# A change to a kernel

A Trainium2 kernel in raw Bass. Each change is traced through the code before it is run; then its result is given, and at the end why.

## The inputs

From the reference program:

~~~python
D_MODEL = 1024
BATCH = 1
SEQ = 512
DEPTH = 1
DEC_BATCH = 1
DEC_SEQ = 32
PAST_LEN = 256
CHUNK = 64
Q_BLOCK = 128
HEAD_DIM = 64
N_HEADS_A = 8
N_HEADS_B = 8
WIDTH_A = N_HEADS_A * HEAD_DIM
WIDTH_B = N_HEADS_B * HEAD_DIM
IDX_HEADS = 8
IDX_DIM = 64
TOPK_MAX = 256
ROPE_THETA = 500000.0
EPS = 1e-6
NEG_INF = -1e30
D_IN = 4 * WIDTH_A + IDX_HEADS * IDX_DIM + IDX_DIM + IDX_HEADS + 4 * WIDTH_B + 2 * D_MODEL
kernel_name = "dsa_stickbreaking_gated_hybrid_step"
_drawn_inputs = setup_inputs
def setup_inputs(seed: int = 0) -> dict:
    key = jax.random.key(seed)
    ks = jax.random.split(key, 16)
    nrm = lambda k, shape, scale: jax.random.normal(k, shape, jnp.float32) * scale
    return {
        "x_prompt": nrm(ks[0], (BATCH, SEQ, D_MODEL), 1.0),
        "x_sample": nrm(ks[1], (DEC_BATCH, DEC_SEQ, D_MODEL), 1.0),
        "cache_a_k": nrm(ks[2], (DEPTH, DEC_BATCH, PAST_LEN, N_HEADS_A, HEAD_DIM), 1.0),
        "cache_a_v": nrm(ks[3], (DEPTH, DEC_BATCH, PAST_LEN, N_HEADS_A, HEAD_DIM), 1.0),
        "cache_idx_k": nrm(ks[4], (DEPTH, DEC_BATCH, PAST_LEN, IDX_DIM), 1.0),
        "cache_b_k": nrm(ks[5], (DEPTH, DEC_BATCH, PAST_LEN, N_HEADS_B, HEAD_DIM), 1.0),
        "cache_b_v": nrm(ks[6], (DEPTH, DEC_BATCH, PAST_LEN, N_HEADS_B, HEAD_DIM), 1.0),
        "norm_g": 1.0 + nrm(ks[7], (DEPTH, D_MODEL), 0.02),
        "w_in": nrm(ks[8], (DEPTH, D_MODEL, D_IN), D_MODEL ** -0.5),
        "q_norm_g": 1.0 + nrm(ks[9], (DEPTH, HEAD_DIM), 0.02),
        "k_norm_g": 1.0 + nrm(ks[10], (DEPTH, HEAD_DIM), 0.02),
        "idx_k_norm_g": 1.0 + nrm(ks[11], (DEPTH, IDX_DIM), 0.02),
        "w_a_out": nrm(ks[12], (DEPTH, WIDTH_A, D_MODEL), WIDTH_A ** -0.5),
        "w_b_out": nrm(ks[13], (DEPTH, WIDTH_B, D_MODEL), WIDTH_B ** -0.5),
        "w_o": nrm(ks[14], (DEPTH, D_MODEL, D_MODEL), D_MODEL ** -0.5),
    }
def setup_inputs(seed=0):
    import zlib
    import numpy as np
    out = dict(_drawn_inputs(seed))
    spreads = {}
    factors = {'cache_b_k': 3.033, 'norm_g': 2.844, 'q_norm_g': 8.0, 'idx_k_norm_g': 2.759}
    for name, (base, spread) in spreads.items():
        noise = np.random.default_rng([zlib.crc32(name.encode()), seed]).standard_normal(out[name].shape)
        drawn = base * np.exp(spread * noise) if base else spread * noise
        out[name] = __import__('jax').numpy.asarray(drawn.astype(out[name].dtype))
    for name, factor in factors.items():
        out[name] = (out[name] * factor).astype(out[name].dtype)
    return out
~~~

## The kernel

This version passes the check below. Parts that the changes do not touch are left out, as marked.

~~~python
from contextlib import ExitStack
import numpy as np
import concourse.bass as bass
from concourse import mybir
F32 = mybir.dt.float32
F32R = mybir.dt.float32r
BF16 = mybir.dt.bfloat16
ALU = mybir.AluOpType
ACT = mybir.ActivationFunctionType
AX = mybir.AxisListType
P = 128
D = 1024
KC = D // P
SEQ, DEC, PAST = 512, 32, 256
NT = SEQ + DEC
HALF_NT = NT // 2
H, HD = 8, 64
PAIRS = H // 2
W = H * HD
EC = W // P
# ... lines 21 to 24 left out
KEYS = SEQ + SKEYS
EPS = 1e-6
NEG = -1e30
TAKEN = -3e38
ROT = HD // 4
HR = ROT // 2
UC = 256
TILES = [(0, P), (P, P), (2 * P, P), (3 * P, P), (SEQ, DEC)]
QA, KA, VA, UA, QI = (W * i for i in range(5))
KI = QI + W
WI = KI + HD
QB = WI + H
KB, VB, UB = QB + W, QB + 2 * W, QB + 3 * W
GA = QB + 4 * W
GB = GA + D
KW = HD + H
FIRST = KW + W
# ... lines 42 to 45 left out
KIND = {"vb": "tm", "ka": "tm", "qa": "tm", "va": "tm", "kb": "fm", "qb": "fm", "ub": "fm", "ua": "fm"}
COL = {"vb": VB, "kb": KB, "qb": QB, "ka": KA, "qa": QA, "va": VA, "ua": UA, "ub": UB}
UNITS = [(n, KIND[n[:2]]) for n in ("vb0", "vb1", "ka0", "ka1", "kb0", "kb1", "qb0", "qb1", "ub0", "qa0", "qa1", "ub1",
                                    "ua0", "ua1", "va0", "va1")]
N_PROJ = len(UNITS)
EARLY_GATES = 2
# ... lines 52 to 61 stand in the diff
FIRST_GROUP, LAST_GROUP = {}, {}
for _u in range(GROUPED):
# ... lines 64 to 68 left out
    LAST_GROUP[_u] = len(GROUPS) - 1
def groups_of(*names):
    return [g for n in names for g in range(FIRST_GROUP[U[n]], LAST_GROUP[U[n]] + 1)]
STEPS = [(p, blocks) for p in range(PAIRS) for blocks in ((3,), (2,), (1, 0))]
N_STEPS = len(STEPS) + 1
# ... lines 74 to 79 left out
POST_B = groups_of("va0")
A_FILL = groups_of("va1", "gate0", "gate1")
U_GROUPS = groups_of("ub0", "ub1", "ua0", "ua1")
# ... lines 83 to 102 left out
BANK = []
# ... lines 104 to 106 left out
    elif _g in PRE_B:
        BANK.append((6, 7, 2, 3)[PRE_B.index(_g) % 4])
    elif _g in B_FILL:
        BANK.append((7, 2, 3)[B_FILL.index(_g) % 3])
    elif _g in POST_B:
        BANK.append((7, 6)[POST_B.index(_g) % 2])
    elif _g in A_FILL:
# ... lines 114 to 119 left out
    return sum(1 for k in range(g + 1) if ON_ACT[k] == act)
# ... lines 121 to 124 left out
    return None
def unit_cols(u):
# ... lines 127 to 132 stand in the diff
    return sum(kind != "mix" for _, kind in UNITS[:u])
ITEMS = ([("iq", p) for p in range(PAIRS)] + [("ik", 0), ("is", 0)]
# ... lines 135 to 139 left out
ITEM_BANK = [n % 6 for n in range(len(ITEMS))]
SCORED = [3, 2, 1, "s"]
SUM_FIRST = 6
# ... lines 143 to 149 stand in the diff
          idx_k_norm_g, rope_const, w_units, w_mixes,
          y_fm, new_a_k_p, new_a_v_p, new_idx_k_p, new_b_k_fm, new_b_v_p,
          new_a_k_s, new_a_v_s, new_idx_k_s, new_b_v_s):
    with ExitStack() as ctx:
        place = [(nc.sbuf_base + 63) // 64 * 64]
        def sb_at(name, cols, dt, at):
            return nc.alloc_sbuf_tensor_at(name, [P, cols], dt, offset=at)
        def sb(name, cols, dt=F32):
            at = place[0]
            place[0] += (4 * cols + 31) // 32 * 32
            return sb_at(name, cols, dt, at)
        def sem(name):
            return ctx.enter_context(nc.semaphore(name))
        def by(c, ap):
            return ap.rearrange("p (c n) -> p c n", c=c)
# ... lines 165 to 170 stand in the diff
        vals = by(7, sb("vals", 7 * W)[:, :])
# ... lines 172 to 205 stand in the diff
        nrs = by(5, sb("nrs", 5 * H)[:, :])
        wis = by(5, sb("wis", 5 * H)[:, :])
# ... lines 208 to 228 left out
        ikT = by(2, sb_at("ikT", 2 * KEYS, F32R, at_k)[:, :])
        relus = by(4, wk_flat[:, 0:4 * SEQ])
# ... lines 231 to 249 stand in the diff
        x_in = [sem(f"x_in{c}") for c in range(KC)]
        f_in, x0_in, x_hi0 = sem("f_in"), sem("x0_in"), sem("x_hi0")
        raw_ready = [sem("raw_ready0"), sem("raw_ready1")]
        const_in, cache_i_in, cache_bk_in, cache_bv_in, cache_ak_in, cache_av_in, res_in = (
            sem(n) for n in ("const_in", "cache_i_in", "cache_bk_in", "cache_bv_in", "cache_ak_in", "cache_av_in",
                             "res_in"))
        w_hi, w_lo, const_ready = (sem(n) for n in ("w_hi", "w_lo", "const_ready"))
# ... lines 257 to 263 left out
        sample_rows, group_done, group_act, group_dve = (
            sem(n) for n in ("sample_rows", "group_done", "group_act", "group_dve"))
        kw_tr, kw_out, ki_ss, ki_rs, i_rows = (sem(n) for n in ("kw_tr", "kw_out", "ki_ss", "ki_rs", "i_rows"))
        item_done, item_hi, item_lo, item_out = (sem(n) for n in ("item_done", "item_hi", "item_lo", "item_out"))
# ... lines 268 to 270 left out
        squared, summed_up, rooted, neg_done = (sem(n) for n in ("squared", "summed_up", "rooted", "neg_done"))
        z_begun, z_done, sig_done, scan_done, a_done, at_done, at_out, pv_done, pv_out = (
            sem(n) for n in ("z_begun", "z_done", "sig_done", "scan_done", "a_done", "at_done", "at_out", "pv_done", "pv_out"))
        lg_done, mx_done, e_done, p_done, pt_done, pt_out, av_done, av_out = (
            sem(n) for n in ("lg_done", "mx_done", "e_done", "p_done", "pt_done", "pt_out", "av_done", "av_out"))
# ... lines 276 to 281 stand in the diff
        def wview(buf, uu):
            return by(2 * EC if UNITS[uu][1] == "mix" else KC, buf[:, uu % 2, 0:unit_cols(uu)])
# ... lines 284 to 288 left out
        def halved(h):
            return slice(HALF_NT * h, HALF_NT * (h + 1))
# ... lines 291 to 298 left out
        def group_out_wait(eng, g):
# ... lines 300 to 314 stand in the diff
            sp.dma_start(stage(0)[:, 1 + HALF_NT:FIRST_AT], x_kw_qi[0][:, 1 + HALF_NT:FIRST_AT]).then_inc(x_in[0], 16)
# ... lines 316 to 362 left out
            group_out_wait(sp, LAST_GROUP[U["va1"]])
            sp.dma_start(rows_p(new_a_v_p), vals[:, 0:4, :]).then_inc(st_va, 16)
            sp.dma_start(rows_s(new_a_v_s), vals[0:DEC, 6, :]).then_inc(st_va, 16)
            sp.wait_ge(bias_done, 1)
            for r in range(4):
# ... lines 368 to 375 stand in the diff
                sp.wait_ge(y_out, g + 1)
                sp.dma_start(y_fm[:, e, halved(h)], res[:, e, halved(h)]).then_inc(st_y, 16)
# ... lines 378 to 382 left out
        def _(pe):
# ... lines 384 to 409 left out
            for c in range(1, KC):
# ... lines 411 to 442 left out
                for b in range(2):
                    mm = pe.matmul(ps[0:2 * DEC, 4, :], xst[:, c, :], fpart[b][:, c, KW:FIRST],
                                   start=False, stop=(c == KC - 1 and b == 1))
                mm.then_inc(chunk_done if c < KC - 1 else qi_done, 1)
# ... lines 447 to 453 stand in the diff
                    group_out_wait(pe, bank_before(g))
                bank = ps[:, BANK[g], :]
# ... lines 456 to 628 left out
            def logits(t):
# ... lines 630 to 646 left out
                else:
                    for p in range(PAIRS):
                        for r in range(2):
                            last = pe.matmul(ps[DEC * p:DEC * p + DEC, bank + r, 0:SKEYS], qP[HD * r:HD * r + HD, p, SEQ:NT],
                                             kT[HD * r:HD * r + HD, p, SEQ:KEYS], start=True, stop=True,
                                             skip_group_check=True)
                last.then_inc(lg_done, 1)
# ... lines 654 to 662 stand in the diff
                        for a, b in PASSES:
                            mm = pe.matmul(ps[:, 2 * f + h, 0:HALF_NT], wview(wpart[b], uu)[:, c, P * f:P * f + P],
                                           xpart[a][:, c, halved(h)], start=(k == 0), stop=(k == 23))
                            k += 1
                if halves[-1] == 1:
                    mm.then_inc(gates_done, 1)
# ... lines 669 to 700 left out
            gate(EARLY_GATES, 0, (1,))
            turn(N_STEPS - 1, prob, p_done, pt_out, pt_done)
# ... lines 703 to 746 stand in the diff
            for g in range(3):
                out_group(g, [KC - 1]).then_inc(y_done, 1)
# ... lines 749 to 755 stand in the diff
        @block.scalar
        def _(act):
            chain = [0]
            def link(ins):
                chain[0] += 1
                ins.then_inc(act_chain, 1)
                act.wait_ge(act_chain, chain[0])
            def w_high(name):
                uu = U[name]
# ... lines 765 to 775 stand in the diff
                        act.wait_ge(y_done, 4 * (int(d) + 1))
                n = unit_cols(uu)
                act.activation(whi[:, uu % 2, 0:n], raw[:, uu % 2, 0:n], ACT.Copy).then_inc(w_hi, 1)
# ... lines 779 to 869 left out
            def unit_next(g):
                if g == LAST_GROUP[GROUPS[g][0]]:
                    w_high(UNITS[GROUPS[g][0] + 2][0])
            def filled(g):
                if ON_ACT[g]:
                    evacuate(g)
                elif UNITS[GROUPS[g][0]][0][0] == "u":
                    sigmoid_u(g)
                unit_next(g)
# ... lines 879 to 995 left out
            def exps(t):
# ... lines 997 to 1000 left out
                for r in range(2):
                    for i in step_blocks(t):
                        o, n = (0, SKEYS) if i == "s" else (BLOCK_COL[i], n_keys(i))
                        pr = prob[:, t % 2, r, o:o + n]
                        last = act.activation(pr, pr, ACT.Exp, bias=nmx[:, k:k + 1], accum_out=esum[:, k:k + 1])
# ... lines 1006 to 1020 stand in the diff
                    if ON_ACT[g]:
                        evacuate(g)
            for d in range(TWOS):
# ... lines 1024 to 1033 stand in the diff
                filled_a(d, 0)
                if ago:
                    turned(ago[1], probT, pt_done, av_done, pt_out)
# ... lines 1037 to 1080 stand in the diff
        def _(dve):
            chain = [0]
            def link(ins):
                chain[0] += 1
                ins.then_inc(dve_chain, 1)
# ... lines 1086 to 1092 stand in the diff
            def x_low(c):
                if c == 0:
# ... lines 1095 to 1198 left out
            def evacuate(g):
                uu, (f, h) = GROUPS[g]
                name = UNITS[uu][0]
# ... lines 1202 to 1208 stand in the diff
                    ins = dve.tensor_tensor(su[:, 2 * int(name[2]) + f, halved(h)], bank, silu_tmp, ALU.mult)
                ins.then_inc(group_dve, 1)
            def filled(g):
                if not ON_ACT[g]:
                    evacuate(g)
            def unit_next(g):
                if g is not None and g == LAST_GROUP[GROUPS[g][0]]:
                    w_low(UNITS[GROUPS[g][0] + 2][0])
# ... lines 1217 to 1398 left out
            def normed(t):
# ... lines 1400 to 1403 left out
                for r in range(2):
                    for i in blocks:
                        o, n = (0, SKEYS) if i == "s" else (BLOCK_COL[i], n_keys(i))
                        pr = prob[:, t % 2, r, o:o + n]
# ... lines 1408 to 1428 stand in the diff
                    for g in a_fill(d - 1):
                        unit_next(g)
# ... lines 1431 to 1435 left out
                if d >= 1 and ends_pair(2 * d - 2):
                    weighed((2 * d - 2) // 3, av_done, av_out, 0, suA)
                for g in fill_d[1:2]:
# ... lines 1439 to 1481 stand in the diff
        def _(pool):
            chain = [0]
            def link(ins):
                chain[0] += 1
                ins.then_inc(pool_chain, 1)
                pool.wait_ge(pool_chain, chain[0])
# ... lines 1488 to 1536 left out
            def filled(g):
                name = UNITS[GROUPS[g][0]][0]
                if UNITS[GROUPS[g][0]][1] == "tm" and g == LAST_GROUP[U[name]]:
                    add_sample(name)
# ... lines 1541 to 1551 left out
            for t in range(N_STEPS + 2):
# ... lines 1553 to 1555 left out
                for k in range(2):
# ... lines 1557 to 1564 stand in the diff
         (1, 1, SEQ, H, HD), (1, 1, SEQ, H, HD), (1, 1, SEQ, HD), (P, PAIRS, NT), (1, 1, SEQ, H, HD),
         (1, 1, DEC, H, HD), (1, 1, DEC, H, HD), (1, 1, DEC, HD), (1, 1, DEC, H, HD)]
# ... lines 1567 to 1576 left out
def by_partition(w):
    rows, cols = w.shape
    return w.reshape(rows // P, P, cols).transpose(1, 0, 2)
def laid_out(inputs):
    w_in, w_a, w_b, w_o = (np.asarray(inputs[n])[0] for n in ("w_in", "w_a_out", "w_b_out", "w_o"))
    tokens = np.concatenate([np.asarray(inputs["x_prompt"])[0], np.asarray(inputs["x_sample"])[0]], axis=0)
    gains = np.asarray(inputs["norm_g"]).reshape(D, 1)
    first = np.concatenate([gains, tokens.T, w_in[:, KI:KI + KW], w_in[:, QI:QI + W]], axis=1)
    units = []
    for name, kind in UNITS:
# ... lines 1587 to 1592 stand in the diff
        elif kind == "out":
            c = UC * int(name[3:])
# ... lines 1595 to 1604 left out
def kernel(**inputs):
# ... lines 1606 to 1610 left out
    for name in _INS:
# ... lines 1612 to 1618 left out
        args.append(nc.dram_tensor(f"in_{name}", a.shape, mybir.dt.from_np(a.dtype), kind="ExternalInput").ap())
    for i, shape in enumerate(_OUTS):
        args.append(nc.dram_tensor(f"out_{i}", shape, F32, kind="ExternalOutput").ap())
# ... lines 1622 to 1626 left out
    _, a_k, a_v, i_k, _, b_v, a_k_s, a_v_s, i_k_s, b_v_s = outs
# ... lines 1628 to 1630 left out
~~~

## The check

Each version is built for the chip and then run in the instruction-level simulator with its race detector on. The run must end, and the outputs must be finite and agree with the reference within bounds. A version can fail by a data race, a semaphore race, a deadlock, NaN or inf, wrong values, a read of memory that it has not written, or a refusal by the build. The simulator fills memory that was never written with NaN and refuses most reads of bytes that still belong to an earlier tile.

## Change 1, to the kernel above

~~~diff
--- before.py
+++ after.py
@@ -52,10 +52,9 @@
 UNITS += [(f"gate{d}", "gate") for d in range(EARLY_GATES)]
 GROUPED = len(UNITS)
 UNITS += [("gate2", "gate")]
-for _d in range(D // P):
-    UNITS += [(f"mix{_d}", "mix")]
-    if _d + 3 < D // P:
-        UNITS += [(f"gate{_d + 3}", "gate")]
+FAST = [f"gate{d}" for d in range(3, D // P)]
+UNITS += [(n, "fast") for n in FAST]
+UNITS += [(f"mix{_d}", "mix") for _d in range(D // P)]
 UNITS += [(f"out{_o}", "out") for _o in range(D // UC)]
 U = {name: i for i, (name, _) in enumerate(UNITS)}
 GROUPS = []
@@ -127,6 +126,10 @@
     return 2 * EC * P if UNITS[u][1] == "mix" else KC * UC
 def raw_count(u):
     return 16 * (u // 2 + 1)
+def direct_index(u):
+    return sum(kind != "fast" for _, kind in UNITS[:u])
+def fast_index(u):
+    return sum(kind == "fast" for _, kind in UNITS[:u])
 def sample_units(name):
     return sum(UNITS[v][1] == "tm" for v in range(U[name] + 1))
 def big_index(u):
@@ -143,7 +146,17 @@
 DOTS = [(h, b) for b in SCORED[:3] for h in range(H)] + [(0, "s"), (4, "s")]
 DOT_BANKS = 4
 ROUNDS = {3: TOPK_P // 8, 2: TOPK_P // 8, 1: TOPK_P // 8, "s": TOPK_S // 8}
-MIX_BANK = [4, 4, 4, 4, 4, 4, 0, 4]
+MIX_BANK = [4, 0, 4, 0, 4, 0, 4, 0]
+OUT_BANK = [4, 5, 6, 7, 0, 1, 2, 3]
+FORMS = {"b11": 0, "t1": 1, "t3": 2, "t2": 3, "t4": 4, "b22": 5, "b21": 6}
+QUAD = {"b11": 0, "b12": 1, "b22": 2, "b21": 3}
+PARTS = [("b11",), ("t1", "t3"), ("t2", "t4"), ("b22", "b21")]
+QUARTER = KC * UC // 4
+SLOT = 7 * QUARTER
+PRODUCTS = [("p1", "b11", "x11", "a"), ("p5", "t1", "s1", "b"), ("p6", "t2", "s2", "a"), ("p3", "b22", "s4", "b"),
+            ("p7", "t3", "s3", "a"), ("p2", "b21", "x12", "c"), ("p4", "t4", "x22", "a")]
+AT = {n: k + 1 for k, (n, _, _, _) in enumerate(PRODUCTS)}
+FAST_BANKS = [{"a": 0, "b": 2, "c": 4}, {"a": 1, "b": 3, "c": 5}]
 def n_keys(b):
     return SKEYS if b == "s" else P * (b + 1)
 def build(nc, x_kw_qi, cache_a_k, cache_a_v, cache_idx_k, cache_b_k, cache_b_v, q_norm_g, k_norm_g,
@@ -165,6 +178,7 @@
         xhi = by(KC, sb("xhi", KC * NT, F32R)[:, :])
         xlo = by(KC, sb("xlo", KC * NT, F32R)[:, :])
         raw = by(2, sb("raw", 2 * KC * UC)[:, :])
+        at_whi = place[0]
         whi = by(2, sb("whi", 2 * KC * UC, F32R)[:, :])
         wlo = by(2, sb("wlo", 2 * KC * UC, F32R)[:, :])
         at_v = place[0]
@@ -172,34 +186,36 @@
         at_q = place[0]
         q_flat = sb("q_flat", H * NT)[:, :]
         qP = by(PAIRS, q_flat[:, 0:PAIRS * NT])
-        suA = by(PAIRS, q_flat[:, PAIRS * NT:H * NT])
         at_k = place[0]
         kT = by(PAIRS, sb("kT", PAIRS * KEYS)[:, :])
         at_tm = place[0]
         tm = by(5, sb("tm", 5 * D)[:, :])
+        square = sb("square", W)[:, :]
+        rot = by(2, sb("rot", 2 * 2 * 9 * ROT)[:, :])
+        rB = sb("rB", NT)[:, :]
+        silu_tmp = sb("silu_tmp", HALF_NT)[:, :]
         at_wk = place[0]
         wk_flat = sb("wk", 5 * PACK)[:, :]
         wk = by(5, wk_flat)
         at_o = place[0]
         oT_flat = sb("oT", 2 * PAIRS * NT)[:, :]
         oT = by(2 * PAIRS, oT_flat)
+        suA, suB = oT[:, 0:PAIRS, :], oT[:, PAIRS:2 * PAIRS, :]
+        at_bias = place[0]
         bias = sb("bias", PACK)[:, :]
         bias_s = sb("bias_s", SKEYS)[:, :]
         bias_r = sb("bias_r", SKEYS)[:, :]
         low_part = bias_r[:, 0:UC]
-        square = sb("square", W)[:, :]
-        rot = by(2, sb("rot", 2 * 2 * 9 * ROT)[:, :])
+        xst = by(KC, sb("xst", KC * 2 * DEC, F32R)[:, :])
+        assert place[0] - at_bias >= 4 * PAIRS * NT
         ident = sb("ident", P)[:, :]
-        silu_tmp = sb("silu_tmp", HALF_NT)[:, :]
         ident_b = sb("ident_b", P // 2)[:, :].bitcast(BF16)
         later_s = sb("later_s", DEC // 2)[:, :].bitcast(BF16)
-        xst = by(KC, sb("xst", KC * 2 * DEC, F32R)[:, :])
         rope = by(5, sb("rope", 5 * 32)[:, :])
         gk = by(3, sb("gk", 3 * HD)[:, :])
         xss = sb("xss", 8)[:, :]
         xrs = sb("xrs", 8)[:, :]
         unity = sb("unity", 2)[:, :]
-        rB = sb("rB", NT)[:, :]
         squares = [square, rB[:, 0:W]]
         halves = sb("halves", 5 * H)[:, :]
         nss = by(5, sb("nss", 5 * H)[:, :])
@@ -231,19 +247,35 @@
         sig = wk_flat[:, 0:2048].rearrange("p (d r n) -> p d r n", d=2, r=2)
         rest = wk_flat[:, 2048:4096].rearrange("p (d r n) -> p d r n", d=2, r=2)
         aT = wk_flat[:, 4096:6144].rearrange("p (d r n) -> p d r n", d=2, r=2)
-        suB = oT[:, 0:PAIRS, :]
         start_z = wk_flat[:, 6144:6400].bitcast(BF16)
         later = start_z[:, 3 * P:4 * P]
         prob = wk_flat[:, 0:2048].rearrange("p (d r n) -> p d r n", d=2, r=2)
         probT = wk_flat[:, 2048:4096].rearrange("p (d r n) -> p d r n", d=2, r=2)
-        gring = [by(2, wk_flat[:, c:c + 2 * NT]) for c in (4096, 4096 + 2 * NT, 0)]
-        summed = by(2, wk_flat[:, 2 * NT:4 * NT])
-        ohi = by(2 * PAIRS, sb_at("ohi", 2 * PAIRS * NT, F32R, at_tm)[:, :])
+        v_flat = sb_at("gates_v", 7 * W, F32, at_v)[:, :]
+        gates = ([by(2, wk_flat[:, c:c + 2 * NT]) for c in (4096, 4096 + 2 * NT, 0, 2 * NT, 4 * NT)]
+                 + [by(2, v_flat[:, c:c + 2 * NT]) for c in (0, 2 * NT, 4 * NT)])
+        ohi_a = by(PAIRS, sb_at("ohi_a", PAIRS * NT, F32R, at_tm)[:, :])
+        ohi_b = by(PAIRS, sb_at("ohi_b", PAIRS * NT, F32R, at_bias)[:, :])
         olo = by(2 * PAIRS, sb_at("olo", 2 * PAIRS * NT, F32R, at_o)[:, :])
-        mhi = by(KC, sb_at("mhi", KC * NT, F32R, at_v)[:, :])
-        mlo = by(KC, sb_at("mlo", KC * NT, F32R, at_q + 4 * PAIRS * NT)[:, :])
-        res = by(KC, sb_at("res", KC * NT, F32, at_tm)[:, :])
-        assert at_v + 4 * KC * NT <= at_q + 4 * PAIRS * NT and at_q + 4 * PAIRS * NT + 4 * KC * NT <= at_tm
+        mhi, mlo = xhi, xlo
+        res = by(KC, sb_at("res", KC * NT, F32, at_q)[:, :])
+        half_x = KC // 2 * HALF_NT
+        s_hi, s_lo = {}, {}
+        for k, n in enumerate(("s1", "s2", "s4")):
+            s_hi[n] = by(KC // 2, sb_at(f"{n}_hi", half_x, F32R, at_tm + 8 * k * half_x)[:, :])
+            s_lo[n] = by(KC // 2, sb_at(f"{n}_lo", half_x, F32R, at_tm + 8 * k * half_x + 4 * half_x)[:, :])
+        s_sum = {n: by(KC // 2, sb_at(f"{n}_sum", half_x, F32, at_tm + 8 * k * half_x + 4 * half_x)[:, :])
+                 for k, n in enumerate(("s1", "s2", "s4"))}
+        high_sum = by(KC // 2, sb_at("high_sum", half_x, F32, at_tm)[:, :])
+        assert at_tm + 24 * half_x <= at_wk
+        for n, c, h in (("x11", 0, 0), ("x12", 4, 0), ("s3", 0, 1), ("x22", 4, 1)):
+            s_hi[n] = xhi[:, c:c + KC // 2, HALF_NT * h:HALF_NT * (h + 1)]
+            s_lo[n] = xlo[:, c:c + KC // 2, HALF_NT * h:HALF_NT * (h + 1)]
+        s3_sum = by(KC // 2, v_flat[:, 4 * NT:4 * NT + half_x])
+        slots_hi = [sb_at(f"slot_hi{k}", SLOT, F32R, at)[:, :] for k, at in enumerate((at_q, at_whi))]
+        slots_lo = [sb_at(f"slot_lo{k}", SLOT, F32R, at + 4 * SLOT)[:, :] for k, at in enumerate((at_q, at_whi))]
+        slots_t = [sb_at(f"slot_t{k}", SLOT, F32, at + 4 * SLOT)[:, :] for k, at in enumerate((at_q, at_whi))]
+        assert at_q + 8 * SLOT <= at_tm and at_whi + 8 * SLOT <= at_v
         PS = ctx.enter_context(nc.psum_tensor("PS", [P, 8 * 512], F32))
         ps = by(8, PS[:, :])
         flat = PS[:, :]
@@ -276,6 +308,10 @@
         u_sig, o_hi, o_lo, q_turned = (sem(n) for n in ("u_sig", "o_hi", "o_lo", "q_turned"))
         gates_done, gates_sig, mix_done, mix_used, mixed, m_hi, m_lo = (
             sem(n) for n in ("gates_done", "gates_sig", "mix_done", "mix_used", "mixed", "m_hi", "m_lo"))
+        s_summed, s_high, s_low, s3_summed, s3_high, s3_low = (
+            sem(n) for n in ("s_summed", "s_high", "s_low", "s3_summed", "s3_high", "s3_low"))
+        t_done, f_hi_done, f_lo_done, f_done, f_act, f_dve, f_sig = (
+            sem(n) for n in ("t_done", "f_hi_done", "f_lo_done", "f_done", "f_act", "f_dve", "f_sig"))
         y_done, y_out = sem("y_done"), sem("y_out")
         st_ki, st_kb, st_vb, st_ka, st_va, st_y = (sem(n) for n in ("st_ki", "st_kb", "st_vb", "st_ka", "st_va", "st_y"))
         act_chain, dve_chain, pool_chain = sem("act_chain"), sem("dve_chain"), sem("pool_chain")
@@ -300,15 +336,15 @@
             eng.wait_ge(group_act if ON_ACT[g] else group_dve, outs_by(ON_ACT[g], g))
         def gates_counted(d, f):
             return 2 * (d - EARLY_GATES) + f + 1
-        def gates_sigmoid(d, f):
-            return 2 * d + f + 1
         block = ctx.enter_context(nc.Block())
         @block.sync
         def _(sp):
             def load_unit(name):
                 uu = U[name]
-                if uu >= 2:
-                    sp.wait_ge(w_lo, uu - 1)
+                if uu >= 2 and UNITS[uu - 2][1] == "fast":
+                    sp.wait_ge(f_lo_done, len(PARTS) * (fast_index(uu - 2) + 1))
+                elif uu >= 2:
+                    sp.wait_ge(w_lo, direct_index(uu - 2) + 1)
                 src = w_mixes[int(name[3:])] if UNITS[uu][1] == "mix" else w_units[big_index(uu)]
                 sp.dma_start(raw[:, uu % 2, 0:unit_cols(uu)], src).then_inc(raw_ready[uu % 2], 16)
             sp.dma_start(stage(0)[:, 0:1 + HALF_NT], x_kw_qi[0][:, 0:1 + HALF_NT]).then_inc(x0_in, 16)
@@ -368,8 +404,8 @@
                 sp.dma_start(bias_r[32 * r:32 * r + 32, :], bias_s[0:DEC, :]).then_inc(bias_rep, 16)
             for name, _ in UNITS[U["gate2"]:]:
                 load_unit(name)
-                if name == "out1":
-                    sp.wait_ge(mix_done, D // P)
+                if name == "mix2":
+                    sp.wait_ge(f_done, len(PRODUCTS) * len(FAST))
                     sp.dma_start(res, x_kw_qi.rearrange("c p n -> p c n")[:, :, 1:FIRST_AT]).then_inc(res_in, 16)
             for g in range(2 * KC):
                 e, h = divmod(g, 2)
@@ -447,7 +483,7 @@
             def group(g):
                 uu, part = GROUPS[g]
                 if g == FIRST_GROUP[uu]:
-                    pe.wait_ge(w_lo, uu + 1)
+                    pe.wait_ge(w_lo, direct_index(uu) + 1)
                 if g == PRE_B[2]:
                     pe.wait_ge(relu_done, len(DOTS))
                 if bank_before(g) is not None:
@@ -654,9 +690,7 @@
             def gate(d, f, halves=(0, 1)):
                 uu = U[f"gate{d}"]
                 if f == 0:
-                    pe.wait_ge(w_lo, uu + 1)
-                if d > EARLY_GATES:
-                    pe.wait_ge(gates_sig, gates_sigmoid(d - 1, f))
+                    pe.wait_ge(w_lo, direct_index(uu) + 1)
                 for h in halves:
                     k = 0
                     for c in range(KC):
@@ -703,44 +737,87 @@
             gate(EARLY_GATES, 1, (0,))
             weigh_a(N_STEPS - 1)
             gate(EARLY_GATES, 1, (1,))
-            opart, mpart = (ohi, olo), (mhi, mlo)
+            def weights_of(i, form, part):
+                o = QUARTER * FORMS[form]
+                return by(KC // 2, (slots_hi, slots_lo)[part][i % 2][:, o:o + QUARTER])
+            def fast_gate(i):
+                banks = FAST_BANKS[i % 2]
+                for n, form, block_, b in PRODUCTS:
+                    part = [form in p for p in PARTS].index(True)
+                    pe.wait_ge(f_lo_done, len(PARTS) * i + part + 1)
+                    if n == "p1":
+                        if i >= 2:
+                            pe.wait_ge(f_act, 4 * (i - 2) + 4)
+                        else:
+                            pe.wait_ge(gates_sig, 1)
+                    elif n == "p5":
+                        if i == 0:
+                            pe.wait_ge(s_low, 3)
+                        if i >= 2:
+                            pe.wait_ge(f_dve, 3 * (i - 2) + 1)
+                        else:
+                            pe.wait_ge(gates_sig, 2)
+                    elif n == "p6":
+                        pe.wait_ge(f_act, 4 * i + 1)
+                    elif n == "p3":
+                        pe.wait_ge(f_act, 4 * i + 2)
+                    elif n == "p7":
+                        pe.wait_ge(f_act, 4 * i + 3)
+                        if i == 0:
+                            pe.wait_ge(s3_low, 1)
+                    elif n == "p2":
+                        if i >= 2:
+                            pe.wait_ge(f_dve, 3 * (i - 2) + 3)
+                        else:
+                            pe.wait_ge(pt_out, N_STEPS)
+                    else:
+                        pe.wait_ge(f_dve, 3 * i + 2)
+                    opens = n in ("p1", "p5", "p2")
+                    for c in range(KC // 2):
+                        for k, (a, w) in enumerate(PASSES):
+                            mm = pe.matmul(ps[:, banks[b], 0:HALF_NT], weights_of(i, form, w)[:, c, :],
+                                           (s_hi, s_lo)[a][block_][:, c, :], start=(opens and c + k == 0),
+                                           stop=(c == KC // 2 - 1 and k == 2), skip_group_check=True)
+                    mm.then_inc(f_done, 1)
+            for i in range(len(FAST)):
+                fast_gate(i)
+            mpart = (mhi, mlo)
+            def o_of(part, br, c):
+                return olo[:, PAIRS * br + c, :] if part else (ohi_b if br else ohi_a)[:, c, :]
             def mix(d):
                 uu = U[f"mix{d}"]
-                pe.wait_ge(w_lo, uu + 1)
+                pe.wait_ge(w_lo, direct_index(uu) + 1)
                 if d == 0:
-                    pe.wait_ge(o_lo, 2 * PAIRS + 1)
-                    pe.wait_ge(pt_out, N_STEPS)
-                    group_out_wait(pe, LAST_GROUP[U["gate1"]])
-                elif MIX_BANK[d] == 0:
-                    pe.wait_ge(gates_sig, gates_sigmoid(D // P - 1, 1))
-                else:
-                    pe.wait_ge(mix_used, d if MIX_BANK[d - 1] == 4 else d - 1)
-                for br in range(2):
+                    pe.wait_ge(f_dve, 3 * len(FAST))
+                elif d == 1:
+                    pe.wait_ge(f_act, 4 * len(FAST))
+                else:
+                    pe.wait_ge(mix_used, d - 1)
+                for br in (1, 0):
                     for h in range(2):
                         k = 0
                         for c in range(EC):
+                            if d == 0 and h == 0:
+                                pe.wait_ge(o_lo, PAIRS * (1 - br) + c + 1)
                             for a, b in PASSES:
                                 mm = pe.matmul(ps[:, MIX_BANK[d] + 2 * br + h, 0:HALF_NT],
                                                wview(wpart[b], uu)[:, EC * br + c, :],
-                                               opart[a][:, EC * br + c, halved(h)], start=(k == 0), stop=(k == 11))
+                                               o_of(a, br, c)[:, halved(h)], start=(k == 0), stop=(k == 11))
                                 k += 1
                 mm.then_inc(mix_done, 1)
             for d in range(D // P):
                 mix(d)
-                if d + EARLY_GATES + 1 < D // P:
-                    for f in range(2):
-                        gate(d + EARLY_GATES + 1, f)
             def out_group(g, chunks):
                 e, h = divmod(g, 2)
                 uu = U[f"out{e // 2}"]
                 for c in chunks:
                     for a, b in PASSES:
-                        mm = pe.matmul(ps[:, g % 8, 0:HALF_NT], wview(wpart[b], uu)[:, c, P * (e % 2):P * (e % 2) + P],
+                        mm = pe.matmul(ps[:, OUT_BANK[g % 8], 0:HALF_NT], wview(wpart[b], uu)[:, c, P * (e % 2):P * (e % 2) + P],
                                        mpart[a][:, c, halved(h)], start=(c + a + b == 0), stop=(c == KC - 1 and a == 1))
                 return mm
             pe.wait_ge(mix_used, D // P - 1)
             pe.wait_ge(m_lo, D // P - 1)
-            pe.wait_ge(w_lo, U["out0"] + 1)
+            pe.wait_ge(w_lo, direct_index(U["out0"]) + 1)
             for g in range(3):
                 out_group(g, range(KC - 1))
             pe.wait_ge(m_lo, D // P)
@@ -749,7 +826,7 @@
             pe.wait_ge(mix_used, D // P)
             for g in range(3, 2 * KC):
                 if g % 4 == 0:
-                    pe.wait_ge(w_lo, U[f"out{g // 4}"] + 1)
+                    pe.wait_ge(w_lo, direct_index(U[f"out{g // 4}"]) + 1)
                 if g >= 8:
                     pe.wait_ge(y_out, g - 7)
                 out_group(g, range(KC)).then_inc(y_done, 1)
@@ -765,11 +842,11 @@
                 act.wait_ge(raw_ready[uu % 2], raw_count(uu))
                 if uu >= 2:
                     v = uu - 2
-                    kind, d = UNITS[v][1], UNITS[v][0][4:] if UNITS[v][1] == "gate" else UNITS[v][0][3:]
+                    kind, d = UNITS[v][1], UNITS[v][0][3:]
                     if v < GROUPED:
                         act.wait_ge(group_done, LAST_GROUP[v] + 1)
-                    elif kind == "gate":
-                        act.wait_ge(gates_done, gates_counted(int(d), 1))
+                    elif kind == "fast":
+                        act.wait_ge(f_done, len(PRODUCTS) * (len(FAST) - 1))
                     elif kind == "mix":
                         act.wait_ge(mix_done, int(d) + 1)
                     else:
@@ -1006,15 +1083,20 @@
                         k += 1
                 last.then_inc(e_done, 1)
             def high_b(c):
+                if c == 0:
+                    act.wait_ge(mx_done, N_STEPS)
+                    act.wait_ge(sample_rows, sample_units("va1"))
                 act.wait_ge(pv_out, 5)
-                act.activation(ohi[:, PAIRS + c, :], oT[:, PAIRS + c, :], ACT.Copy).then_inc(o_hi, 1)
+                act.activation(ohi_b[:, c, :], oT[:, PAIRS + c, :], ACT.Copy).then_inc(o_hi, 1)
             def high_a(c):
-                if c < PAIRS:
-                    act.wait_ge(av_out, c + 1)
-                    act.activation(ohi[:, c, 0:SEQ], oT[:, c, 0:SEQ], ACT.Copy).then_inc(o_hi, 1)
-                else:
-                    act.wait_ge(av_out, PAIRS + 1)
-                    act.activation(ohi[:, 0:PAIRS, SEQ:NT], oT[:, 0:PAIRS, SEQ:NT], ACT.Copy).then_inc(o_hi, 1)
+                if c == 0:
+                    act.wait_ge(f_done, len(PRODUCTS) * (len(FAST) - 1) + AT["p7"])
+                act.wait_ge(av_out, PAIRS + 1)
+                act.activation(ohi_a[:, c, :], oT[:, c, :], ACT.Copy).then_inc(o_hi, 1)
+            def sum_high(k):
+                act.wait_ge(s_summed, k + 1)
+                n = ("s1", "s2", "s4")[k]
+                act.activation(s_hi[n], s_sum[n], ACT.Copy).then_inc(s_high, 1)
             act.wait_ge(st_ka, 32)
             def filled_a(d, k):
                 for g in a_fill(d)[k:k + 1]:
@@ -1024,10 +1106,6 @@
                 now, ago = steps_of(d), steps_of(d - 1)
                 if ago:
                     turned(ago[0], probT, pt_done, av_done, pt_out)
-                if d in (1, 2):
-                    high_b(2 * d - 2)
-                if d in (3, 4, 6):
-                    high_a({3: 0, 4: 1, 6: 2}[d])
                 exps(now[0])
                 if d == TWOS - 1:
                     act.activation(top[:, 0, 0:2], unity, ACT.Sigmoid)
@@ -1037,44 +1115,75 @@
                 filled_a(d, 1)
                 if len(now) == 2:
                     exps(now[1])
-                if d in (1, 2):
-                    high_b(2 * d - 1)
                 if d == 0:
                     unit_next(POST_B[-1])
                 for g in a_fill(d):
-                    unit_next(g)
-            high_a(PAIRS - 1)
+                    if g != A_FILL[-1]:
+                        unit_next(g)
+                if d in (3, 4, 5):
+                    sum_high(d - 3)
+            def fast_high(i, part):
+                uu = U[FAST[i]]
+                if part == 0:
+                    act.wait_ge(raw_ready[uu % 2], raw_count(uu))
+                    if i >= 2:
+                        act.wait_ge(f_done, len(PRODUCTS) * (i - 1))
+                    elif i == 1:
+                        act.wait_ge(gates_done, gates_counted(EARLY_GATES, 1))
+                    else:
+                        act.wait_ge(lg_done, N_STEPS)
+                first = PARTS[part][0]
+                o, n = QUARTER * FORMS[first], QUARTER * len(PARTS[part])
+                if first in QUAD:
+                    src = raw[:, uu % 2, QUARTER * QUAD[first]:QUARTER * QUAD[first] + n]
+                else:
+                    act.wait_ge(t_done, 3 * i + (1 if first == "t1" else 3))
+                    src = slots_t[i % 2][:, o:o + n]
+                act.activation(slots_hi[i % 2][:, o:o + n], src, ACT.Copy).then_inc(f_hi_done, 1)
             turned(N_STEPS - 1, probT, pt_done, av_done, pt_out)
-            high_a(PAIRS)
-            for d in range(EARLY_GATES):
-                group_out_wait(act, LAST_GROUP[U[f"gate{d}"]])
-                act.activation(gring[d], gring[d], ACT.Sigmoid).then_inc(gates_sig, 2)
-            def sigmoid_gate(d):
-                if d == EARLY_GATES:
-                    act.wait_ge(pt_done, N_STEPS)
-                else:
-                    act.wait_ge(mixed, d - 2)
-                for f in range(2):
-                    act.wait_ge(gates_done, gates_counted(d, f))
-                    act.activation(by(2, gring[d % 3][:, f, :]), ps[:, 2 * f:2 * f + 2, 0:HALF_NT],
-                                   ACT.Sigmoid).then_inc(gates_sig, 1)
+            fast_high(0, 0)
+            act.wait_ge(pt_done, N_STEPS)
+            act.wait_ge(gates_done, gates_counted(EARLY_GATES, 0))
+            act.activation(by(2, gates[EARLY_GATES][:, 0, :]), ps[:, 0:2, 0:HALF_NT], ACT.Sigmoid).then_inc(gates_sig, 1)
+            for part in range(1, len(PARTS)):
+                fast_high(0, part)
+            act.wait_ge(gates_done, gates_counted(EARLY_GATES, 1))
+            act.activation(by(2, gates[EARLY_GATES][:, 1, :]), ps[:, 2:4, 0:HALF_NT], ACT.Sigmoid).then_inc(gates_sig, 1)
+            act.wait_ge(s3_summed, 1)
+            act.activation(s_hi["s3"], s3_sum, ACT.Copy).then_inc(s3_high, 1)
+            def taken(i, product, f, h):
+                act.wait_ge(f_done, len(PRODUCTS) * i + AT[product])
+                bank = ps[:, FAST_BANKS[i % 2]["b" if product == "p5" else "a"], 0:HALF_NT]
+                act.activation(gates[EARLY_GATES + 1 + i][:, f, halved(h)], bank, ACT.Copy).then_inc(f_act, 1)
+            def next_high(i, part):
+                if i + 1 < len(FAST):
+                    fast_high(i + 1, part)
+                elif part in (1, 3):
+                    w_high(f"mix{part // 2}")
+            for i in range(len(FAST)):
+                taken(i, "p1", 0, 0)
+                next_high(i, 0)
+                taken(i, "p5", 1, 1)
+                next_high(i, 1)
+                taken(i, "p6", 1, 0)
+                next_high(i, 2)
+                if i < PAIRS:
+                    high_b(i)
+                next_high(i, 3)
+                if i == len(FAST) - 1:
+                    for c in range(PAIRS):
+                        high_a(c)
+                taken(i, "p4", 0, 1)
+                if i < EARLY_GATES:
+                    group_out_wait(act, LAST_GROUP[U[f"gate{i}"]])
+                    act.activation(gates[i], gates[i], ACT.Sigmoid).then_inc(gates_sig, 2)
+                act.wait_ge(f_dve, 3 * i + 3)
+                g = gates[EARLY_GATES + 1 + i]
+                act.activation(g, g, ACT.Sigmoid).then_inc(f_sig, 1)
             for d in range(D // P):
-                if d + EARLY_GATES < D // P:
-                    if d + EARLY_GATES + 1 < D // P:
-                        w_high(f"gate{d + EARLY_GATES + 1}")
-                    sigmoid_gate(d + EARLY_GATES)
-                if d == 5:
-                    w_high("mix6")
-                if d == 6:
-                    w_high("out0")
                 act.wait_ge(mixed, d + 1)
-                act.activation(mhi[:, d, :], summed[:, d % 2, :], ACT.Copy).then_inc(m_hi, 1)
-                if d + 1 <= 5:
-                    w_high(f"mix{d + 1}")
-                elif d == 5:
-                    w_high("mix7")
-                elif d == 7:
-                    w_high("out1")
+                act.activation(mhi[:, d, :], gates[d][:, 0, :], ACT.Copy).then_inc(m_hi, 1)
+                w_high(f"mix{d + 2}" if d + 2 < D // P else f"out{d + 2 - D // P}")
             for o in range(2, D // UC):
                 w_high(f"out{o}")
         @block.vector
@@ -1086,7 +1195,7 @@
                 dve.wait_ge(dve_chain, chain[0])
             def w_low(name):
                 uu = U[name]
-                dve.wait_ge(w_hi, uu + 1)
+                dve.wait_ge(w_hi, direct_index(uu) + 1)
                 n = unit_cols(uu)
                 dve.tensor_tensor(wlo[:, uu % 2, 0:n], raw[:, uu % 2, 0:n], whi[:, uu % 2, 0:n].bitcast(F32),
                                   ALU.subtract).then_inc(w_lo, 1)
@@ -1202,7 +1311,7 @@
                 bank = ps[:, BANK[g], 0:HALF_NT]
                 if name[0] == "g":
                     dve.wait_ge(group_done, g + 1)
-                    ins = dve.tensor_copy(gring[int(name[4:])][:, f, halved(h)], bank)
+                    ins = dve.tensor_copy(gates[int(name[4:])][:, f, halved(h)], bank)
                 else:
                     dve.wait_ge(u_sig, U_GROUPS.index(g) + 1)
                     su = suA if name[1] == "a" else suB
@@ -1408,21 +1517,15 @@
                         last = dve.tensor_scalar(pr, pr, rsum[:, k:k + 1], None, ALU.mult)
                         k += 1
                 last.then_inc(p_done, 1)
-            def low(count, v):
-                dve.wait_ge(o_hi, count)
-                dve.tensor_tensor(olo[v], oT[v], ohi[v].bitcast(F32), ALU.subtract).then_inc(o_lo, 1)
-            every = slice(None)
-            low_early = {2: (0,), 4: (2,), 5: (4,)}
-            low_late = {2: (1,), 4: (3,), 5: (5,), 6: (6,)}
-            def low_of(c):
-                low(c + 1, (every, PAIRS + c, every) if c < PAIRS else (every, c - PAIRS, slice(0, SEQ)))
+            def o_low(c):
+                dve.wait_ge(o_hi, c + 1)
+                n, hi = (PAIRS + c, ohi_b[:, c, :]) if c < PAIRS else (c - PAIRS, ohi_a[:, c - PAIRS, :])
+                dve.tensor_tensor(olo[:, n, :], oT[:, n, :], hi.bitcast(F32), ALU.subtract).then_inc(o_lo, 1)
             for d in range(TWOS):
                 now, fill_d = steps_of(d), a_fill(d)
                 if d >= 2 and ends_pair(2 * d - 3):
                     weighed((2 * d - 3) // 3, av_done, av_out, 0, suA)
                 masked(now[0])
-                for c in low_early.get(d, ()):
-                    low_of(c)
                 if d == 1:
                     unit_next(POST_B[-1])
                 if d >= 1:
@@ -1439,43 +1542,69 @@
                     filled(g)
                 if len(now) == 2:
                     normed(now[1])
-                for c in low_late.get(d, ()):
-                    low_of(c)
             weighed(PAIRS - 1, av_done, av_out, 0, suA)
-            unit_next(A_FILL[-1])
-            low_of(2 * PAIRS - 1)
+            def fast_low(i, part):
+                dve.wait_ge(f_hi_done, len(PARTS) * i + part + 1)
+                if part == 1:
+                    dve.wait_ge(t_done, 3 * i + 2)
+                uu, first = U[FAST[i]], PARTS[part][0]
+                o, n = QUARTER * FORMS[first], QUARTER * len(PARTS[part])
+                lo, hi = slots_lo[i % 2][:, o:o + n], slots_hi[i % 2][:, o:o + n].bitcast(F32)
+                if first in QUAD:
+                    src = raw[:, uu % 2, QUARTER * QUAD[first]:QUARTER * QUAD[first] + n]
+                else:
+                    src = slots_t[i % 2][:, o:o + n]
+                dve.tensor_tensor(lo, src, hi, ALU.subtract).then_inc(f_lo_done, 1)
+            fast_low(0, 0)
             weighed(PAIRS, av_done, av_out, 0, suA)
-            low(2 * PAIRS + 1, (every, slice(0, PAIRS), slice(SEQ, NT)))
+            for part in range(1, len(PARTS)):
+                fast_low(0, part)
+            dve.wait_ge(s3_high, 1)
+            dve.tensor_tensor(s_lo["s3"], s3_sum, s_hi["s3"].bitcast(F32), ALU.subtract).then_inc(s3_low, 1)
+            def added(i, product, copied, f, h):
+                dve.wait_ge(f_act, 4 * i + copied)
+                dve.wait_ge(f_done, len(PRODUCTS) * i + AT[product])
+                bank = ps[:, FAST_BANKS[i % 2][{"p3": "b", "p7": "a", "p2": "c"}[product]], 0:HALF_NT]
+                v = gates[EARLY_GATES + 1 + i][:, f, halved(h)]
+                dve.tensor_tensor(v, v, bank, ALU.add).then_inc(f_dve, 1)
+            def next_low(i, part):
+                if i + 1 < len(FAST):
+                    fast_low(i + 1, part)
+                elif part in (1, 3):
+                    w_low(f"mix{part // 2}")
+            for i in range(len(FAST)):
+                next_low(i, 0)
+                next_low(i, 1)
+                added(i, "p3", 3, 1, 0)
+                next_low(i, 2)
+                added(i, "p7", 2, 1, 1)
+                if i >= 1:
+                    o_low(i - 1)
+                next_low(i, 3)
+                added(i, "p2", 1, 0, 0)
+            for c in range(PAIRS, 2 * PAIRS):
+                o_low(c)
             for d in range(D // P):
-                if d + EARLY_GATES < D // P:
-                    if d + EARLY_GATES + 1 < D // P:
-                        w_low(f"gate{d + EARLY_GATES + 1}")
-                    else:
-                        w_low("mix6")
                 dve.wait_ge(mix_done, d + 1)
-                dve.wait_ge(gates_sig, gates_sigmoid(d, 1))
+                if d <= EARLY_GATES:
+                    dve.wait_ge(gates_sig, 2 * (EARLY_GATES + 1))
+                else:
+                    dve.wait_ge(f_sig, d - EARLY_GATES)
                 for f in range(2):
-                    v = by(2, gring[d % 3][:, f, :])
+                    v = by(2, gates[d][:, f, :])
                     last = dve.tensor_tensor(v, v, ps[:, MIX_BANK[d] + 2 * f:MIX_BANK[d] + 2 * f + 2, 0:HALF_NT], ALU.mult)
                 last.then_inc(mix_used, 1)
                 dve.wait_ge(mix_used, d + 1)
-                if d >= 2:
-                    dve.wait_ge(m_lo, d - 1)
-                dve.tensor_tensor(summed[:, d % 2, :], gring[d % 3][:, 0, :], gring[d % 3][:, 1, :], ALU.add).then_inc(mixed, 1)
-                if d == 6:
-                    w_low("out0")
+                dve.tensor_tensor(gates[d][:, 0, :], gates[d][:, 0, :], gates[d][:, 1, :], ALU.add).then_inc(mixed, 1)
                 dve.wait_ge(m_hi, d + 1)
-                dve.tensor_tensor(mlo[:, d, :], summed[:, d % 2, :], mhi[:, d, :].bitcast(F32), ALU.subtract).then_inc(m_lo, 1)
-                if d <= 4:
-                    w_low(f"mix{d + 1}")
-                elif d != 6:
-                    w_low({5: "mix7", 7: "out1"}[d])
+                dve.tensor_tensor(mlo[:, d, :], gates[d][:, 0, :], mhi[:, d, :].bitcast(F32), ALU.subtract).then_inc(m_lo, 1)
+                w_low(f"mix{d + 2}" if d + 2 < D // P else f"out{d + 2 - D // P}")
             dve.wait_ge(res_in, 16)
             for g in range(2 * KC):
                 e, h = divmod(g, 2)
                 dve.wait_ge(y_done, g + 1)
                 v = res[:, e, halved(h)]
-                dve.tensor_tensor(v, v, ps[:, g % 8, 0:HALF_NT], ALU.add).then_inc(y_out, 1)
+                dve.tensor_tensor(v, v, ps[:, OUT_BANK[g % 8], 0:HALF_NT], ALU.add).then_inc(y_out, 1)
                 if g % 4 == 3 and g // 4 + 2 < D // UC:
                     w_low(f"out{g // 4 + 2}")
         @block.gpsimd
@@ -1557,8 +1686,57 @@
                     filled(mine[k])
                     if Q_SQUARE + 2 <= 2 * t + k < Q_SQUARE + 7:
                         roots(2 * t + k - Q_SQUARE + 3)
-            for g in POST_B + A_FILL[:5]:
+            for g in POST_B:
                 filled(g)
+            def sums(out, a, b, op):
+                return pool.tensor_tensor(out, a, b, op)
+            def x_part(n, part):
+                c, h = {"11": (0, 0), "12": (4, 0), "21": (0, 1), "22": (4, 1)}[n]
+                return (xhi, xlo)[part][:, c:c + KC // 2, halved(h)].bitcast(F32)
+            pool.wait_ge(item_done, len(ITEMS))
+            pool.wait_ge(st_ka, 32)
+            group_out_wait(pool, U_GROUPS[-1])
+            sums(high_sum, x_part("21", 0), x_part("22", 0), ALU.add)
+            link(sums(s_sum["s1"], x_part("21", 1), x_part("22", 1), ALU.add))
+            link(sums(s_sum["s1"], s_sum["s1"], high_sum, ALU.add))
+            link(sums(s_sum["s2"], s_sum["s1"], x_part("11", 0), ALU.subtract))
+            pool.sem_inc(s_summed, 1)
+            for g in A_FILL[:5]:
+                filled(g)
+            link(sums(s_sum["s2"], s_sum["s2"], x_part("11", 1), ALU.subtract))
+            link(sums(s_sum["s4"], x_part("12", 0), s_sum["s2"], ALU.subtract))
+            pool.sem_inc(s_summed, 1)
+            sums(s_sum["s4"], s_sum["s4"], x_part("12", 1), ALU.add).then_inc(s_summed, 1)
+            for k, n in enumerate(("s1", "s2", "s4")):
+                pool.wait_ge(s_high, k + 1)
+                sums(s_lo[n], s_sum[n], s_hi[n].bitcast(F32), ALU.subtract).then_inc(s_low, 1)
+            def weight_sums(i):
+                uu = U[FAST[i]]
+                pool.wait_ge(raw_ready[uu % 2], raw_count(uu))
+                if i >= 2:
+                    pool.wait_ge(f_done, len(PRODUCTS) * (i - 1))
+                elif i == 1:
+                    pool.wait_ge(gates_done, gates_counted(EARLY_GATES, 1))
+                else:
+                    pool.wait_ge(lg_done, N_STEPS)
+                q = [raw[:, uu % 2, QUARTER * k:QUARTER * (k + 1)] for k in range(4)]
+                t = {n: slots_t[i % 2][:, QUARTER * FORMS[n]:QUARTER * (FORMS[n] + 1)]
+                     for n in ("t1", "t2", "t3", "t4")}
+                both = slots_t[i % 2][:, QUARTER * FORMS["t1"]:QUARTER * (FORMS["t1"] + 2)]
+                pool.tensor_tensor(both, raw[:, uu % 2, QUARTER:3 * QUARTER], raw[:, uu % 2, 0:2 * QUARTER],
+                                   ALU.subtract).then_inc(t_done, 1)
+                pool.wait_ge(t_done, 3 * i + 1)
+                pool.tensor_tensor(t["t2"], q[QUAD["b22"]], t["t1"], ALU.subtract).then_inc(t_done, 1)
+                pool.wait_ge(t_done, 3 * i + 2)
+                pool.tensor_tensor(t["t4"], q[QUAD["b21"]], t["t2"], ALU.subtract).then_inc(t_done, 1)
+            weight_sums(0)
+            pool.wait_ge(av_done, N_STEPS)
+            pool.wait_ge(st_va, 32)
+            link(sums(s3_sum, x_part("11", 0), x_part("21", 0), ALU.subtract))
+            link(sums(s3_sum, s3_sum, x_part("11", 1), ALU.add))
+            sums(s3_sum, s3_sum, x_part("21", 1), ALU.subtract).then_inc(s3_summed, 1)
+            for i in range(1, len(FAST)):
+                weight_sums(i)
 _INS = ["x_kw_qi", "cache_a_k", "cache_a_v", "cache_idx_k", "cache_b_k", "cache_b_v", "q_norm_g", "k_norm_g",
         "idx_k_norm_g", "rope_const", "w_units", "w_mixes"]
 _OUTS = [(P, KC, NT),
@@ -1587,6 +1765,10 @@
         if kind in ("tm", "fm"):
             c = COL[name[:2]] + UC * int(name[2])
             units.append(by_partition(w_in[:, c:c + UC]))
+        elif kind == "fast":
+            c = P * int(name[4:])
+            a, b = (by_partition(w_in[:, k + c:k + c + P]) for k in (GA, GB))
+            units.append(np.concatenate([a[:, 0:4], b[:, 0:4], b[:, 4:8], a[:, 4:8]], axis=1).reshape(P, KC, UC))
         elif kind == "gate":
             c = P * int(name[4:])
             units.append(by_partition(np.concatenate([w_in[:, GA + c:GA + c + P], w_in[:, GB + c:GB + c + P]], axis=1)))
~~~

### Trace

1. Hunks in order.
   - `UNITS`: gate3..gate7 become kind "fast" at indices 19..23, mix0..7 at 24..31, out0..3 at 32..35.
   - New helpers `direct_index` and `fast_index`.
   - `MIX_BANK`, `OUT_BANK`, and the seven-product tables; `FAST_BANKS` holds 0/2/4 and 1/3/5.
   - SBUF: `suA` moves into `oT`, where `suB` already was; `square`, `rot`, `rB`, `silu_tmp` sit after `tm`; `ohi_b` lies over the biases; `gates` lie in wk and vals; mhi/mlo are xhi/xlo; `res` is at `at_q`; the slots lie over q/k and over whi/wlo.
   - New semaphores s_*, s3_*, t_done, f_*.
   - Sync: `load_unit` waits and the `res` load.
   - PE: `fast_gate`, `mix`, `out_group`.
   - ACT: `high_a/b`, `sum_high`, `fast_high`, `taken`, and the sigmoids.
   - DVE: `o_low`, `fast_low`, `added`, and the mixing loop.
   - Pool: the sums of x and of weights.
   - Host: quadrant layout of fast units.

2. Algebra. The raw quadrants are b11, b12, b22, b21. The instruction into `both` gives t1 = b12-b11 and t3 = b22-b12. Then t2 = b22-t1 and t4 = b21-t2, the negative of the usual form. On the x side, s1 = x21+x22, s2 = s1-x11, s4 = x12-s2, s3 = x11-x21.
   - Bank a holds P1, P1+P6, +P7, +P4. The last goes to (f0,h1), with the right sign.
   - (1,0) = P1+P6+(P5+P3), (1,1) = P5+(P1+P6+P7), (0,0) = P1+P2. All four quarters are right.

3. Unit counters. mix0 has `direct_index(24)` = 19, so its waits are for 20. gate2 is the 19th direct unit, so mix0 is the 20th. Loading fast5 (v=19) waits f_lo_done 4; loading mix0 (v=22) waits 16; loading mix1 waits 20; loading mix2 waits w_lo 20. ACT skips `A_FILL[-1]` and DVE's explicit `unit_next(A_FILL[-1])` is gone, so neither reaches fast3 on the printed lines, provided `a_fill(TWOS-1)` holds the last group (its body is left out). The counts agree.

4. PSUM. i=0: p1 writes bank 0 after gates_sig 1 (banks 0 and 1 read); p5 writes bank 2 after gates_sig 2. p2 writes bank 4 after pt_out. Are transposed probabilities still unread there? pt_out 13 covers the last `turned`; closed.
   i=2: p1 waits f_act 4 (p4 of i=0 taken), p5 waits f_dve 1, p2 waits f_dve 3. Inside a gate, p6 waits f_act 4i+1, p3 4i+2, p7 4i+3, p4 f_dve 3i+2. So a bank is never written while it is being read.
   i=4, then mix0 on 4..7 after f_dve 15, mix1 on 0..3 after f_act 20, and mix d after mix_used d-1. out groups 0..2 use 4,5,6 after mix_used 7, when mix6 has been read; bank 7 and the rest follow mix_used 8. Closed.

5. Slots. Each takes 8*3584 = 28672 bytes. Slot 0 runs over q_flat and kT, whose readers are the logits; ACT and Pool both wait lg_done 13. Slot 1 covers most of whi/wlo (32768 bytes) after gates_done 2. i=2 waits f_done 7, i=4 waits 21. mix0's `w_high` waits f_done 28, so slot 1 (i=3) is free. `res` over slot 0 waits f_done 35. Pool's raw reads end before f_lo_done of part 2, since `fast_high` waits t_done 3i+3. Closed.

6. s buffers. 24*1088 = 26112 bytes; tm+square+rot+rB = 20480+2048+2304+2176 = 27008, so `silu_tmp` is untouched. Pool waits item_done, st_ka and the last U group first. `high_sum` has no increment of its own, but the next Pool instruction is linked before the third reads it. Each Q7 core starts the next instruction only after its own share, and completion needs all eight (Trainium skill, GPSIMD Engine Reference), so that link covers both. `s_lo` over `s_sum` is element by element. `ohi_a` is 8704 bytes, exactly s1's two halves, and waits f_done 33, past p5. Who else used `square`, `rot` or the upper half of `oT` at those times is in omitted lines.

7. s3 and gates. `s3_sum` lies in vals, after av_done 13 and st_va 32. `s_hi["s3"]` replaces x21 after gates_done 2 and s3_summed; p7 of i=0 waits s3_low. `gates[7]` covers the same words only from i=4. `gates[3]` covers prob and probT after PE has passed `weigh_a(12)`. `gates[5]` and `gates[6]` in vals follow p7 of i=0, which carries the store wait along. `ohi_b` over the biases waits mx_done 13 and sample_rows. Closed.

8. Deadlock walk. In round i, ACT takes p1, converts part 0 of i+1, takes p5, part 1, takes p6, part 2, high_b, part 3, takes p4, then waits f_dve 3i+3. DVE does low 0, low 1, adds p3, low 2, adds p7, o_low(i-1), low 3, adds p2. DVE needs only ACT items issued before p4's take. PE's p4 needs f_dve 3i+2, reached earlier. Pool for i+1 needs f_done 7i. In the last round mix0/mix1 stand in for the conversions, their loads free at f_lo_done 16 and 20. No cycle.

9. Sigmoid of a fast gate, on ACT:
   `taken(i, "p4", 0, 1)` writes `gates[EARLY_GATES + 1 + i][:, 0, halved(1)]` and increments f_act to 4i+4. Then `act.wait_ge(f_dve, 3 * i + 3)`, then `act.activation(g, g, ACT.Sigmoid)` over the whole tile, those 272 columns included.
   Does any wait cover the p4 copy? The only wait before the sigmoid at i=2 is f_dve 9. DVE reaches 9 at `added(2, "p2", 1, 0, 0)`, which waited f_act 9 and f_done 20 (14+6); before it, `added` p3 had waited f_act 11. The p4 copy is f_act 12, and p4's matmuls are f_done 21. Nothing DVE waited on includes f_act 12, so f_dve 9 can be reached with the copy unfinished.

10. Does ACT's own order close it? Its queue is strict FIFO, yet the Trainium skill's "VectorE: DVE Perf Modes" reports stale same-engine reads without a semaphore, a ScalarE case among them, and says the vendor's compiler wants a semaphore for same-engine read-after-write. Its measurements are not this exact shape; one intervening op cured the DVE ones. At i=0 and 1 the sigmoid of `gates[i]` may stand between; at i=2,3,4 no instruction does.
    The code treats same-engine dependences as needing waits: `link` waits on act_chain, Pool waits its own t_done, DVE waits mix_used d+1 before summing. No `wait_ge(f_act, 4 * i + 4)` stands on ACT. In the detector's terms this is a write, and a read plus rewrite, of the same SBUF bytes with no semaphore between, already at i=0: f_dve 3 does not imply f_act 4, and group_out_wait counts older groups.

11. Remaining places. DVE's `added` touches words ACT wrote, under f_act 4i+3, 4i+2 and 4i+1, each the right copy. mix's o_lo waits run 1..4 for br=1 and 5..8 for br=0, matching `o_low`. mhi over xhi follows mix_done 1, when all fast products have ended. The multiply in mix waits gates_sig 6 or f_sig d-2. All hold.

12. Ranking. The arithmetic, banks, counts and progress hold on the printed lines. One fault remains and is there on every schedule: ACT's sigmoid reads the p4 quarter that ACT itself has just copied, with no wait on f_act 4i+4. In-order execution might still leave the numbers right, so a race report is the likely form. The forecast is that the race detector stops the run at the first fast gate's sigmoid. The uncertainty is whether the detector counts this same-engine pair, which the surrounding self-waits suggest it does.

Verdict before the run: it fails with a data race (chance of passing: 13 in 100).

### Result

The version failed with a data race.

~~~text
RaceCondition: Single-core race (core 0)
READ(wk_62) without proper synchronization with prior op WRITE(wk_62) which is Activation instruction #335, but this READ is only synchronized with Activation instructions through #334.
Prior Instruction I-5337 : ACT Activation wait:S[f_done]>=7 out=[dt.float32@wk_62_set+1360:[[6400, 128], [1, 272]]] in=[dt.float32@PS_set:[[4096, 128], [1, 272]], 0, 1, 0] func=ActivationFunctionType.Copy  update:S[f_act]++1
Current Instruction I-5341 : ACT Activation wait:S[f_dve]>=3 out=[dt.float32@wk_62_set+1088:[[6400, 128], [1, 1088]]] in=[dt.float32@wk_62_set+1088:[[6400, 128], [1, 1088]], 0, 1, 0] func=ActivationFunctionType.Sigmoid  update:S[f_sig]++1
~~~

## Trying a fix

Steps 9 and 10 found this. Activation #335 is round 0's `taken(i, "p4", 0, 1)`, writing 272 columns at offset 1360; the sigmoid reads 1088 columns from 1088. Its f_dve 3 wait reaches only #334. ACT must wait for its own f_act 4.

~~~diff
--- before.py
+++ after.py
@@ -1178,4 +1178,5 @@
                     group_out_wait(act, LAST_GROUP[U[f"gate{i}"]])
                     act.activation(gates[i], gates[i], ACT.Sigmoid).then_inc(gates_sig, 2)
+                act.wait_ge(f_act, 4 * i + 4)
                 act.wait_ge(f_dve, 3 * i + 3)
                 g = gates[EARLY_GATES + 1 + i]
~~~

Each round makes four f_act increments, all issued before the new wait, so `4 * i + 4` is reachable and covers the p4 copy; f_dve still covers the three additions. No buffer or other count moves, and no cycle arises because p4 needs only earlier ACT work. The risk is a second fault in later rounds, the mixing loop or the numerical bounds, which the stopped run never reached. Chance of passing: 76 in 100.

The patched version passed the check.

The pass confirms that one self-wait on f_act clears the race and that no second fault stopped the check; the patched version was not run on a chip. The patch cures the fault: the sigmoid is now ordered after the fourth copy's completion as well as the three additions. It keeps the whole change.

## Why change 1 failed

The rule comes from the message: for the detector, issue order on ACT alone does not order a write before the same engine's later read. Before the change, ACT's sigmoids of the later gates read PSUM under `gates_done`, and those of the early gates waited with `group_out_wait`.

Chip harm is unclear. The Trainium skill's "VectorE: DVE Perf Modes" reports stale same-engine reads measured on VectorE and for a ScalarE accumulator output used as the next scale. Here ScalarE reads the tile as its streamed input, which is neither case.

The trace in hindsight. The forecast was right. Step 9 decided it, and step 10 placed the fault already at i=0. The result settles step 12's doubt whether the detector counts a same-engine pair.

Step 8 is incomplete at one value: "Pool for i+1 needs f_done 7i". For i=0, `weight_sums(1)` waits `gates_counted(EARLY_GATES, 1)` = 2 on gates_done; 7i holds from i=1. The no-cycle finding is unaffected.

Step 3 rested on the left-out `a_fill`, and step 6 left earlier users of `square`, `rot` and `oT` to omitted lines. The trace named no second fault, and the patched version showed none.

To carry over. When a change lets one engine write parts of a tile, another engine add to other parts, and the first then process the whole tile, check each part's last writer against the waits. Off TensorE, a part that the other engine never touched still needs a wait that covers the first engine's write, or an explicit drain; a wait on that write's own count is one such wait.
